# A change to a kernel

A Trainium2 kernel in raw Bass. Each change is traced through the code before it is run; then its result is given, and at the end why.

## The inputs

From the reference program:

~~~python
D_MODEL = 1024
BATCH = 1
SEQ = 256
DEPTH = 2
GRID_W = 64
CTX_LEN = 256
NA_HEADS = 8
NA_HEAD_DIM = 64
NA_WIDTH = NA_HEADS * NA_HEAD_DIM
NA_KR_MAX = 8
NA_KC = 16
SC_WIDTH = D_MODEL - NA_WIDTH
SC_CONV_W = 3
IN_WIDTH = 3 * NA_WIDTH + 3 * SC_WIDTH
CONF_CONV_W = 31
N_EXPERTS = 16
N_GROUPS = 4
EXPERTS_PER_GROUP = N_EXPERTS // N_GROUPS
TOP_K = 2
EXPERT_FF = 512
N_EVEN = (DEPTH + 1) // 2
N_ODD = DEPTH // 2
EPS = 1e-6
kernel_name = "hybrid_natten_shortconv_conformer_grouped_moe_dit"
SPLITS = [NA_WIDTH, 2 * NA_WIDTH, 3 * NA_WIDTH, 3 * NA_WIDTH + SC_WIDTH, 3 * NA_WIDTH + 2 * SC_WIDTH]
_drawn_inputs = setup_inputs
def setup_inputs(seed: int = 0) -> dict:
    key = jax.random.key(seed)
    ks = iter(jax.random.split(key, 32))
    nrm = lambda shape, s: jax.random.normal(next(ks), shape, jnp.float32) * s
    d = D_MODEL
    return {
        "x": nrm((BATCH, SEQ, d), 1.0),
        "c": nrm((BATCH, d), 1.0),
        "ctx": nrm((BATCH, CTX_LEN, d), 1.0),
        "c_ctx": nrm((d,), 1.0),
        "norm1_g": 1.0 + nrm((DEPTH, d), 0.02),
        "norm2_g": 1.0 + nrm((DEPTH, d), 0.02),
        "w_mod": nrm((DEPTH, d, 6 * d), 0.5 * d ** -0.5),
        "b_mod": nrm((DEPTH, 6 * d), 0.02),
        "na_w_in": nrm((N_EVEN, d, IN_WIDTH), d ** -0.5),
        "na_rpb": nrm((N_EVEN, NA_HEADS, 2 * NA_KR_MAX - 1, 2 * NA_KC - 1), 0.02),
        "sc_conv_w": nrm((N_EVEN, SC_CONV_W, SC_WIDTH), SC_CONV_W ** -0.5),
        "ab_w_out": nrm((N_EVEN, d, d), d ** -0.5),
        "cf_pw1_w": nrm((N_ODD, d, 2 * d), d ** -0.5),
        "cf_pw1_b": nrm((N_ODD, 2 * d), 0.02),
        "cf_dw_w": nrm((N_ODD, CONF_CONV_W, d), CONF_CONV_W ** -0.5),
        "cf_dw_b": nrm((N_ODD, d), 0.02),
        "cf_ln_g": 1.0 + nrm((N_ODD, d), 0.02),
        "cf_ln_b": nrm((N_ODD, d), 0.02),
        "cf_pw2_w": nrm((N_ODD, d, d), d ** -0.5),
        "cf_pw2_b": nrm((N_ODD, d), 0.02),
        "router_w": nrm((d, N_EXPERTS), d ** -0.5),
        "router_b": nrm((N_EXPERTS,), 0.01),
        "moe_w1": nrm((DEPTH, N_EXPERTS, d, EXPERT_FF), d ** -0.5),
        "moe_w3": nrm((DEPTH, N_EXPERTS, d, EXPERT_FF), d ** -0.5),
        "moe_w2": nrm((DEPTH, N_EXPERTS, EXPERT_FF, d), EXPERT_FF ** -0.5),
        "final_g": 1.0 + nrm((d,), 0.02),
    }
def setup_inputs(seed=0):
    import zlib
    import numpy as np
    out = dict(_drawn_inputs(seed))
    spreads = {}
    factors = {'na_rpb': 64.0,
     'cf_pw1_b': 5.407,
     'cf_ln_g': 16.992,
     'cf_ln_b': 7.218,
     'cf_pw2_b': 13.894,
     'final_g': 8.093}
    for name, (base, spread) in spreads.items():
        noise = np.random.default_rng([zlib.crc32(name.encode()), seed]).standard_normal(out[name].shape)
        drawn = base * np.exp(spread * noise) if base else spread * noise
        out[name] = __import__('jax').numpy.asarray(drawn.astype(out[name].dtype))
    for name, factor in factors.items():
        out[name] = (out[name] * factor).astype(out[name].dtype)
    return out
~~~

## The kernel

This version passes the check below. Parts that the changes do not touch are left out, as marked.

~~~python
from contextlib import ExitStack
import concourse.bass as bass
from concourse import mybir
F32 = mybir.dt.float32
F32R = mybir.dt.float32r
I32 = mybir.dt.int32
ALU = mybir.AluOpType
ACT = mybir.ActivationFunctionType
AX = mybir.AxisListType
P = 128
D = 1024
KC = D // P
# ... lines 13 to 18 left out
HEADS = 8
DH = 64
# ... lines 21 to 27 left out
PER_GROUP = EXPERTS // GROUPS
FF = 512
FC = FF // P
# ... lines 31 to 34 left out
UNIT = 1024
RAW = 8
SPL = 6
BLOCK = 256
DENSE = 2
# ... lines 40 to 45 stand in the diff
C_SLOT = C_ROW + TILES * P
C_MASK = C_SLOT + TILES
# ... lines 48 to 50 left out
C_STACK = C_OFF + PER_GROUP ** 2
C_TOK = C_STACK + QUAD
C_N = C_TOK + NT
R_C, R_CC, R_G, R_B, R_CONV, R_PW1, R_DWB, R_LNG, R_LNB = 0, 8, 16, 24, 40, 52, 68, 76, 84
R_N = 92
R_EARLY = R_CONV
# ... lines 57 to 60 left out
BA, BB, BC, BY, BT, BX = (0, 2), (1, 3), 3, 4, 6, 7
# ... lines 62 to 68 left out
def first_stream():
    out = []
    def mod(v):
        out.extend(("mod", v, k) for k in range(KC))
    def w(name, c0, width):
        for c in range(c0, c0 + width, BLOCK):
            out.extend(("w", name, c, h) for h in range(DENSE))
    def among(name_cols, mods_, per):
        m = [("mod", v, k) for v in mods_ for k in range(KC)]
        first = len(out)
        for name, c0, width in name_cols:
            w(name, c0, width)
        units = out[first:]
        del out[first:]
        for i, u in enumerate(units):
            here = int((i + 1) * per) - int(i * per)
            out.extend(m[:here])
            del m[:here]
            out.append(u)
        out.extend(m)
    mod(0)
# ... lines 90 to 101 stand in the diff
        pw1.extend(("w", "pw1", c, h) for h in range(DENSE))
        pw1.extend(("w", "pw1", D + c, h) for h in range(DENSE))
        pw2.extend(("w", "pw2", c, h) for h in range(DENSE))
    mod = lambda v: [("mod", v, k) for k in range(KC)]
    return mod(8) + pw1 + pw2[:SPL] + mod(9) + mod(10) + pw2[SPL:] + mod(11)
FIRST = first_stream()
SECOND = second_stream()
SECOND_U = len(FIRST) + GROUPS * W_GROUP
MOD_AT = [base + i for base, stream in ((0, FIRST), (SECOND_U, SECOND)) for i, u in enumerate(stream) if by_tensor(u)]
def tensor_count(u):
    return sum(m <= u for m in MOD_AT)
def done_count(u):
    return u + 1 - tensor_count(u)
W_IN = sum(u[0] == "w" and u[1] == "in" for u in FIRST)
W_FIRST = sum(u[0] == "w" for u in FIRST)
# ... lines 117 to 120 left out
SECOND_AT = [SECOND_U + i for i, u in enumerate(SECOND) if not by_tensor(u)]
assert W_GROUP % RAW == 0 and W_GROUP % SPL == 0
PER = {
# ... lines 124 to 147 left out
class Turn:
    def __init__(self, L, g, sems, spill=None, spill_raw=None, after=None):
        self.L, self.g, self.sems, self.spill, self.spill_raw, self.after = L, g, sems, spill, spill_raw, after or {}
    def wait(self, eng, name, k):
        if name in self.after:
            eng.wait_ge(self.sems[name], self.after[name] + k)
            return
        per, base = (f(self.L) for f in PER[name])
        if self.spill is None:
            eng.wait_ge(self.sems[name], self.g * per + (base + k))
        elif k <= 0:
            eng.wait_ge(self.sems[name], GROUPS * per + base + k)
        else:
            eng.wait_ge(self.spill[name], k)
    def sem(self, name):
        return (self.sems if self.spill is None else self.spill)[name]
    def loaded(self, eng, j):
        u = MOE_U[self.L] + j
        if self.spill is None:
            eng.wait_ge(self.sems["raw_in"][u % RAW], self.g * (16 * W_GROUP // RAW) + 16 * (u // RAW + 1))
        else:
            eng.wait_ge(self.spill_raw[u % RAW], 16 * (j // RAW + 1))
    def loaded_sem(self, j):
        u = MOE_U[self.L] + j
        return (self.sems["raw_in"] if self.spill is None else self.spill_raw)[u % RAW]
def program(nc, x, c, ctx, c_ctx, norm1_g, norm2_g, w_mod, b_mod, na_w_in, na_rpb, sc_conv_w, ab_w_out,
            cf_pw1_w, cf_pw1_b, cf_dw_w, cf_dw_b, cf_ln_g, cf_ln_b, cf_pw2_w, cf_pw2_b, router_w, router_b,
            moe_w1, moe_w3, moe_w2, final_g, consts, bias_scratch, mod_scratch, tok_scratch0, tok_scratch1, y_scratch0, y_scratch1, out):
    with ExitStack() as stack:
        def sb(name, shape, dt=F32):
            return stack.enter_context(nc.sbuf_tensor(name, shape, dt))
        def sem(name):
            return stack.enter_context(nc.semaphore(name))
        raw = sb("raw", [P, RAW, UNIT])
# ... lines 182 to 193 left out
        ones = sb("ones", [P, P])
# ... lines 195 to 201 left out
        pair = sb("pair", [P, KC, QUAD])
# ... lines 203 to 205 left out
        def at(name, shape, kb, dt=F32, base=None):
            n = 4
            for s in shape[1:]:
                n *= s
            where = (arena if base is None else base) + int(kb * 1024)
            assert base is not None or int(kb * 1024) + n <= room, (name, kb, room)
            return nc.alloc_sbuf_tensor_at(name, shape, dt, offset=where)
        hThi = at("hThi", [P, 2, KC, SEQ], 0, F32R)
        hTlo = at("hTlo", [P, 2, KC, SEQ], 16, F32R)
        hx = at("hx", [P, NT, D], 32)
# ... lines 216 to 227 stand in the diff
        klo = at("klo", [P, 4, SEQ + CTX], 24, F32R)
        qhi = at("qhi", [P, 4, SEQ], 48, F32R)
# ... lines 230 to 236 left out
        bias = at("bias", [P, HEADS, NT, SEQ], 2 * D * 4 / 1024, base=mods_at)
# ... lines 238 to 243 left out
        xglo = at("xglo", [P, KC, P], 20, F32R)
        silu = at("silu", [P, 2, FF], 24)
# ... lines 246 to 251 stand in the diff
        pick = at("pick", [P, NT, PICKS * P], 8)
        spread_of = at("spread_of", [P, PER_GROUP, SEQ], 46, F32R)
# ... lines 254 to 290 left out
        ps = stack.enter_context(nc.psum_tensor("ps", [P, 8, HALF], F32))
# ... lines 292 to 299 left out
        raw_in = [sem(f"raw_in{i}") for i in range(RAW)]
        w_rounded = sem("w_rounded")
        unit_done = sem("unit_done")
        tensor_unit = sem("tensor_unit")
        w_used = sem("w_used")
# ... lines 305 to 310 stand in the diff
        ones_set = sem("ones_set")
        rows_T = sem("rows_T")
# ... lines 313 to 321 left out
        early_rest = sem("early_rest")
# ... lines 323 to 337 left out
        rpb_out = sem("rpb_out")
        bias_in = [sem(f"bias_in{h}") for h in range(HEADS)]
# ... lines 340 to 371 left out
        hidT_rounded = sem("hidT_rounded")
# ... lines 373 to 395 left out
        spill_raw = [sem(f"spill_raw_in{i}") for i in range(RAW)]
        sems = {"w_rounded": w_rounded, "w_used": w_used, "unit_done": unit_done, "xg_rounded": xg_rounded,
                "xg_rest": xg_rest, "silu_set": silu_set, "hid_set": hid_set, "hid_T": hid_T,
                "hidT_rounded": hidT_rounded, "hidT_rest": hidT_rest, "y_scaled": y_scaled, "y_rounded": y_rounded,
                "y_rest": y_rest, "scattered": scattered, "x_added": x_added, "raw_in": raw_in,
# ... lines 401 to 404 left out
        def wide_turn(i):
            return Turn(1, GROUPS - 1 + i, sems, after={n: v + i * ONE_WIDE[n] for n, v in AFTER_LOOP.items()})
# ... lines 407 to 412 left out
        def dense(tile, n, h=None):
# ... lines 414 to 419 stand in the diff
            which, value = TILE_END[n]
# ... lines 421 to 423 left out
        def _(eng):
            def free(u):
                if u >= RAW:
                    last = u - RAW
                    if last in MOD_AT:
                        eng.wait_ge(tensor_unit, tensor_count(last))
                    else:
                        eng.wait_ge(unit_done, done_count(last))
            def load_dense(stream, u0):
                for i, unit in enumerate(stream):
                    u = u0 + i
                    free(u)
                    if unit[0] == "mod":
                        _, v, k = unit
                        layer, v = divmod(v, 6)
                        eng.dma_start(raw[:, u % RAW, :], w_mod[layer, k * P:(k + 1) * P, v * D:(v + 1) * D]) \
                           .then_inc(raw_in[u % RAW], 16)
                    else:
                        _, name, c0, h = unit
                        eng.dma_start(dense(raw, u), w_dram[name][:, 4 * h:4 * h + 4, c0:c0 + BLOCK]) \
                           .then_inc(raw_in[u % RAW], 16)
            order = expert_order()
            def load_turn(tn, first):
                for j in range(W_GROUP):
                    slot = (MOE_U[tn.L] + j) % RAW
                    tn.wait(eng, "unit_done", j - RAW + 1)
                    if j < RAW and MOE_U[tn.L] + j - RAW in MOD_AT:
                        eng.wait_ge(tensor_unit, tensor_count(MOE_U[tn.L] + j - RAW))
# ... lines 452 to 465 left out
            def load_spill():
# ... lines 467 to 469 left out
                with eng.If(over > 0):
                    tn = spill_turn()
                    load_turn(tn, group * PER_GROUP)
                    tn.wait(eng, "unit_done", W_GROUP)
# ... lines 474 to 476 left out
            def load_ordered():
# ... lines 478 to 483 left out
                with eng.If(over > 0):
                    tn = wide_turn(1)
                    load_turn(tn, first)
                    tn.wait(eng, "unit_done", W_GROUP)
# ... lines 488 to 496 left out
            def replicate(ch):
# ... lines 498 to 500 left out
                for s in range(SHIFTS // 2):
                    for g in range(SHIFTS):
                        eng.dma_start(urep[s * QUAD:(s + 1) * QUAD, ch % 3, g, :],
                                      uT[g * QUAD:(g + 1) * QUAD, ch, s:s + REP]).then_inc(rep_in[ch % 3], 16)
# ... lines 505 to 516 left out
        def _(eng):
# ... lines 518 to 653 left out
        def _(eng):
            A = nc.scalar
            def round_dense(u, n):
                eng.wait_ge(raw_in[u % RAW], 16 * (u // RAW + 1))
                if n >= SPL:
                    eng.wait_ge(w_used, n - SPL + 1)
                A.copy(whi[:, n % SPL, :], raw[:, u % RAW, :]).then_inc(w_rounded, 1)
            def round_turn(tn, j):
                tn.loaded(eng, j)
                tn.wait(eng, "w_used", j - SPL + 1)
                A.copy(whi[:, (MOE_W[tn.L] + j) % SPL, :], raw[:, (MOE_U[tn.L] + j) % RAW, :]).then_inc(tn.sem("w_rounded"), 1)
# ... lines 665 to 688 left out
            A.copy(cols[:, 16:R_EARLY], ps[:, 4, 16:R_EARLY]).then_inc(cols_set, 1)
            first_row = lambda r: r - R_EARLY
            for r, n, src in ((R_CONV, 12, sc_conv_w[0].rearrange("t (k p) -> (t k) p", p=P)),
# ... lines 692 to 695 left out
                eng.dma_start(stage[first_row(r):first_row(r) + n, :], src).then_inc(rows_in, 16)
            table(ACT.Sqrt)
            eng.wait_ge(tensor_unit, KC)
            A.copy(early_rows[:, 0, :], ps[:, 0, 0:QW]).then_inc(rows_copied, 1)
            eng.wait_ge(rows_T, 2)
            A.copy(cols[:, R_EARLY:R_N], ps[:, 5, 0:R_N - R_EARLY]).then_inc(cols_set, 1)
# ... lines 702 to 717 left out
            A.copy(early_rows[:, 1, :], ps[:, 1, 0:QW]).then_inc(rows_copied, 1)
# ... lines 719 to 733 left out
            for n in range(4):
                tile_done(eng, n)
                A.copy(kT[:, n, :], ps[:, n % 4, :]).then_inc(proj_taken, 1)
                if n % 2 == 1:
                    round_upto(6 + n + 1)
            for n in range(8):
                blk, tile = n // 4, n % 4
                tile_done(eng, 4 + n)
                A.copy(vv[:, tile, blk * BLOCK:(blk + 1) * BLOCK], ps[:, n % 4, 0:BLOCK]).then_inc(proj_taken, 1)
                if n % 4 == 3:
                    round_upto(10 + 2 * (blk + 1))
            eng.wait_ge(proj_taken, 4)
            for hp in range(4):
                A.copy(khi[:, hp, :], kT[:, hp, :]).then_inc(k_rounded, 1)
            for n in range(4):
                tile_done(eng, 12 + n)
                A.mul(qhi[:, n, :], ps[:, n % 4, 0:SEQ], float(DH) ** -0.5).then_inc(proj_taken, 1)
                if n % 2 == 1:
                    round_upto(14 + n + 1)
            for n in range(4):
                tile_done(eng, 16 + n)
                A.copy(gcT[:, n, :], ps[:, n % 4, 0:SEQ]).then_inc(proj_taken, 1)
# ... lines 756 to 766 left out
            for n in range(4):
                eng.wait_ge(b_set, n + 1)
                A.copy(catHi[:, 4 + n, :], gated[:, n, :]).then_inc(b_rounded, 1)
            for n in range(1, 16 + 2):
                if 2 <= n < 16:
                    exp_of(n)
                if 1 <= n <= 16:
# ... lines 774 to 779 left out
                    A.copy(probT[:, m % 4], ps[:, m % 2, :].rearrange("p (k n) -> p k n", k=4)).then_inc(probT_set, 1)
                if n >= 2 and (n - 2) % 4 == 3:
                    hp = (n - 2) // 4
                    eng.wait_ge(attended, 2 * (hp + 1))
                    A.copy(catHi[:, hp, :], ps[:, 2 + hp % 2, 0:SEQ]).then_inc(a_rounded, 1)
            round_upto(len(dense_units))
            def gate_copy(tn):
                tn.wait(eng, "spread_T", 1)
                A.copy(gate_of[:], ps[:, BX, GATES:GATES + PER_GROUP]).then_inc(tn.sem("spread_set"), 1)
            def spread_copy(tn, a):
                tn.wait(eng, "spread_T", 2 + a)
                A.copy(spread_of[:, 2 * a:2 * a + 2, :].rearrange("p e n -> p (e n)"), ps[:, BX, :]).then_inc(tn.sem("spread_set"), 1)
            def experts(L):
# ... lines 793 to 795 left out
                for t in range(NT):
                    for a in range(2):
                        n = 8 + 8 * L + 2 * t + a
                        eng.wait_ge(h_T, n + 1)
                        A.copy(hTr[:, 4 * a:4 * a + 4, t * P:(t + 1) * P],
# ... lines 801 to 803 left out
                def silu_of(tn, e):
                    tn.wait(eng, "w_used", W13[e] + 4)
# ... lines 806 to 812 stand in the diff
                def y_round_halves(tn):
                    for a in range(2):
                        cut = slice(a * HALF, (a + 1) * HALF)
                        tn.wait(eng, "y_scaled", a + 1)
                        A.copy(yhi[:, cut], yg[:, cut]).then_inc(tn.sem("y_rounded"), 1)
                def xg_copy(done):
                    for a in range(2):
                        A.copy(xghi[:, 4 * a:4 * a + 4, :], ps[:, a, :].rearrange("p (k n) -> p k n", k=4)).then_inc(done, 1)
# ... lines 821 to 823 left out
                def turn(tn, first=HEAD, ahead=HEAD):
                    for j in range(first, W_GROUP):
# ... lines 826 to 835 stand in the diff
                        xg_round(tn.g, 1)
                def wide_xg_round(tn, i, e):
                    tn.wait(eng, "gathered", e + i)
                    for a in range(2):
                        A.copy((xghi, xg2hi)[e % 2][:, 4 * a:4 * a + 4, :],
                               ps[:, WIDE_XG[e] + a, :].rearrange("p (k n) -> p k n", k=4)).then_inc(tn.sem("xg_rounded"), 1)
                def wide_y_round(tn, e):
                    if e < PER_GROUP - 1:
                        tn.wait(eng, "y_scaled", e + 1)
                        A.copy(y_hi[e][:], yg[:]).then_inc(tn.sem("y_rounded"), 1)
                        return
                    for a in range(2):
                        cut = slice(a * HALF, (a + 1) * HALF)
                        tn.wait(eng, "y_scaled", e + 1 + a)
                        A.copy(y_hi[e][:, cut], yg[:, cut]).then_inc(tn.sem("y_rounded"), 1)
                def wide(i):
# ... lines 852 to 855 left out
                    for j in range(W_GROUP):
# ... lines 857 to 860 left out
                            y_round(Turn(L, GROUPS - 1, sems))
# ... lines 862 to 875 stand in the diff
                early = HEAD - L
# ... lines 877 to 882 left out
                A.copy(posB[:], ps[:, BT, 0:SEQ]).then_inc(route_act, 1)
# ... lines 884 to 925 left out
            A.copy(wq[:].rearrange("p k t -> p (k t)"), ps[:, 5, 0:D // QUAD * STEPS]).then_inc(cols_set, 1)
# ... lines 927 to 950 left out
            for q in range(4):
# ... lines 952 to 956 left out
                A.copy(sThi[:, 2 * q:2 * q + 2, :], sT[:, 2 * q:2 * q + 2, :]).then_inc(s_rounded, 1)
# ... lines 958 to 963 left out
        def _(eng):
# ... lines 965 to 970 left out
            def rest_dense(u, n):
                eng.wait_ge(w_rounded, n + 1)
# ... lines 973 to 987 stand in the diff
                row = mrow[:, v % 2, :]
                sums = V.tensor_tensor(row, ps[:, bank, 0:QW], bmr[:, (v - 2) % 4 if v < 6 else v - 6, :], ALU.add)
                if v in GAINS:
                    link(sums)
                    sums = V.scalar_tensor_tensor(out=row, in0=row, scalar=1.0, in1=gnr[:, GAINS.index(v), :], op0=ALU.add, op1=ALU.mult)
                sums.then_inc(mod_row, 1)
# ... lines 994 to 1019 left out
            for b in range(2):
                half = ps[:, 2, 2 * b * P:2 * (b + 1) * P].rearrange("p (h q r) -> p q h r", h=2, q=4)[:, :, :, 0:2]
# ... lines 1022 to 1029 left out
            def early_remainder(k):
                eng.wait_ge(early_h, k + 1)
                V.tensor_tensor(hTlo[:, 0, k, :], xT[0][:, k, :], hThi[:, 0, k, :], ALU.subtract).then_inc(early_rest, 1)
                eng.wait_ge(early_ctx, k + 1)
                V.tensor_tensor(hTlo[:, 1, k, :], xT[1][:, k, :], hThi[:, 1, k, :], ALU.subtract).then_inc(early_rest, 1)
# ... lines 1035 to 1045 left out
            for hp in range(4):
                eng.wait_ge(k_rounded, hp + 1)
                V.tensor_tensor(klo[:, hp, :], kT[:, hp, :], khi[:, hp, :], ALU.subtract).then_inc(k_rest, 1)
            for n in range(4):
                eng.wait_ge(proj_taken, 12 + n + 1)
                V.scalar_tensor_tensor(out=qlo[:, n, :], in0=ps[:, n % 4, 0:SEQ], scalar=float(DH) ** -0.5, in1=qhi[:, n, :],
                                       op0=ALU.mult, op1=ALU.subtract).then_inc(q_rest, 1)
# ... lines 1053 to 1137 left out
            def experts(L):
# ... lines 1139 to 1230 left out
                def rest_turn(tn, j):
                    n = MOE_W[L] + j
                    tn.wait(eng, "w_rounded", j + 1)
                    V.tensor_tensor(wlo[:, n % SPL, :], raw[:, (MOE_U[L] + j) % RAW, :], whi[:, n % SPL, :],
                                    ALU.subtract).then_inc(tn.sem("unit_done"), 1)
                def spill_remainder(tn):
                    for a in range(2):
                        tn.wait(eng, "xg_rounded", a + 1)
                        V.tensor_tensor(xglo[:, 4 * a:4 * a + 4, :], ps[:, a, :].rearrange("p (k n) -> p k n", k=4),
                                        xghi[:, 4 * a:4 * a + 4, :], ALU.subtract).then_inc(tn.sem("xg_rest"), 1)
                def y_free(g):
                    eng.wait_ge(y_put, g * 16 + (80 * L + 16))
                def y_halves(tn):
# ... lines 1244 to 1246 left out
                    for a in range(2):
                        V.tensor_tensor(yg[:, cuts[a]], ps[:, BY + a, :], g2[:, cuts[a]], ALU.mult).then_inc(tn.sem("y_scaled"), 1)
                    for a in range(2):
                        tn.wait(eng, "y_rounded", a + 1)
                        V.tensor_tensor(ylo[:, cuts[a]], yg[:, cuts[a]], yhi[:, cuts[a]], ALU.subtract).then_inc(tn.sem("y_rest"), 1)
                def xg_remainder(g, ahead=0):
                    for a in range(2):
                        eng.wait_ge(xg_rounded, g * 2 + (8 * L + 1 + a + 2 * ahead))
                        V.tensor_tensor(xglo[:, 4 * a:4 * a + 4, :], ps[:, a, :].rearrange("p (k n) -> p k n", k=4),
                                        xghi[:, 4 * a:4 * a + 4, :], ALU.subtract).then_inc(xg_rest, 1)
# ... lines 1257 to 1262 left out
                def y_remainder(tn):
                    tn.wait(eng, "y_rounded", 1)
                    V.tensor_tensor(ylo[:], yg[:], yhi[:], ALU.subtract).then_inc(tn.sem("y_rest"), 1)
                def x_add(tn, i, bank=BX):
                    t, half = i // 2, i % 2
# ... lines 1268 to 1272 left out
                def hid_mul(tn, e):
                    tn.wait(eng, "silu_set", e + 1)
                    tn.wait(eng, "w_used", W13[e] + 8)
                    if tn.after:
# ... lines 1277 to 1282 left out
                        gate = gspill[:, e:e + 1]
                    V.scalar_tensor_tensor(out=hid[:], in0=silu[:, e % 2, :], scalar=gate, in1=ps[:, BB[e % 2], :],
# ... lines 1285 to 1291 stand in the diff
                    both = rt[:, GSEL:GATE + 1].rearrange("p a t (g e) -> p (a t) g e", g=GROUPS)
                    each = pairs[:, 0, 0:4, :].rearrange("p q (g e) -> p q g e", g=GROUPS)
# ... lines 1294 to 1309 left out
                def turn(tn, first=HEAD, ahead=HEAD, prepare=False):
                    looped = tn.spill is None
                    for j in range(first, W_GROUP):
# ... lines 1313 to 1317 left out
                            if j == 5:
                                y_scale(tn)
# ... lines 1320 to 1326 stand in the diff
                            link(set_spread(cst[:, at_:at_ + 1]))
                            eng.wait_ge(y_back, 16 * (L + 1))
# ... lines 1329 to 1335 stand in the diff
                        xg_remainder(tn.g, 1)
                g2 = (g2keep[:], mods[:, 5 * D:6 * D])[L]
                mod_filled(eng, 6 * L + 5)
                def wide_xg_rest(tn, i, e):
                    for a in range(2):
                        tn.wait(eng, "xg_rounded", 2 * (e - 1 + i) + a + 1)
                        V.tensor_tensor((xglo, xg2lo)[e % 2][:, 4 * a:4 * a + 4, :],
                                        ps[:, WIDE_XG[e] + a, :].rearrange("p (k n) -> p k n", k=4),
                                        (xghi, xg2hi)[e % 2][:, 4 * a:4 * a + 4, :], ALU.subtract).then_inc(tn.sem("xg_rest"), 1)
                def wide_y_scale(tn, e):
                    tn.wait(eng, "w_used", WIDE_Y[e])
                    tn.wait(eng, "y_rest", e)
                    if e < PER_GROUP - 1:
                        V.tensor_tensor(yg[:].rearrange("p (a n) -> p a n", a=2), ps[:, WIDE_BY[e]:WIDE_BY[e] + 2, :],
                                        g2.rearrange("p (a n) -> p a n", a=2), ALU.mult).then_inc(tn.sem("y_scaled"), 1)
                        return
                    for a in range(2):
                        cut = slice(a * HALF, (a + 1) * HALF)
                        V.tensor_tensor(yg[:, cut], ps[:, WIDE_BY[e] + a, :], g2[:, cut], ALU.mult).then_inc(tn.sem("y_scaled"), 1)
                def wide_y_rest(tn, e):
                    if e < PER_GROUP - 1:
                        tn.wait(eng, "y_rounded", e + 1)
                        V.tensor_tensor(y_lo[e][:], yg[:], y_hi[e][:], ALU.subtract).then_inc(tn.sem("y_rest"), 1)
                        return
                    for a in range(2):
                        cut = slice(a * HALF, (a + 1) * HALF)
                        tn.wait(eng, "y_rounded", e + 1 + a)
                        V.tensor_tensor(y_lo[e][:, cut], yg[:, cut], y_hi[e][:, cut], ALU.subtract).then_inc(tn.sem("y_rest"), 1)
                def wide(i):
# ... lines 1365 to 1376 left out
                    for j in range(W_GROUP):
# ... lines 1378 to 1384 left out
                        for e in range(PER_GROUP):
                            if j == W13[e] + 8 + 5:
# ... lines 1387 to 1393 stand in the diff
                            if j == WIDE_Y[e] + 5:
# ... lines 1395 to 1397 left out
                        if i == 0:
                            for k in range(4):
# ... lines 1400 to 1406 stand in the diff
                    for k in range(4):
# ... lines 1408 to 1478 left out
            for t in range(NT):
                rest_second(t + 1)
                for a in range(2):
                    n = 12 + 2 * t + a
                    eng.wait_ge(hT_rounded, n - 8 + 1)
                    hi = fThi[:, 4 * a:4 * a + 4, t * P:(t + 1) * P]
                    lo = fTlo[:, 4 * a:4 * a + 4, t * P:(t + 1) * P]
                    V.tensor_tensor(lo, ps[:, 2 * t + a, :].rearrange("p (k n) -> p k n", k=4), hi, ALU.subtract).then_inc(hT_rest, 1)
# ... lines 1487 to 1524 left out
            for q in range(4):
                eng.wait_ge(s_rounded, q + 1)
                V.tensor_tensor(sTlo[:, 2 * q:2 * q + 2, :], sT[:, 2 * q:2 * q + 2, :], sThi[:, 2 * q:2 * q + 2, :],
                                ALU.subtract).then_inc(s_rest, 1)
# ... lines 1529 to 1550 left out
        def _(eng):
            T = nc.tensor
            def three(dst, lhi, llo, rhi, rlo, first, last):
                T.matmul(dst, lhi, rhi, start=first, stop=False)
                T.matmul(dst, llo, rhi, start=False, stop=False)
                return T.matmul(dst, lhi, rlo, start=False, stop=last)
            mod_units = [(base + i, unit[1], unit[2]) for base, stream in ((0, FIRST), (SECOND_U, SECOND))
                         for i, unit in enumerate(stream) if by_tensor(unit)]
            def mod_unit(bank):
                u, v, k = mod_units.pop(0)
                eng.wait_ge(raw_in[u % RAW], 16 * (u // RAW + 1))
# ... lines 1562 to 1565 left out
            def mods_before(u, most=None):
                while mod_units and mod_units[0][0] < u and most != 0:
                    v, k = mod_units[0][1:]
                    if k == 0 and v >= 4:
                        eng.wait_ge(mod_row, v - 3)
# ... lines 1571 to 1575 left out
            T.transpose(ps[:, 4, 0:R_EARLY], early[:], cst[0:R_EARLY, C_ID:C_ID + R_EARLY]).then_inc(rows_T, 1)
# ... lines 1577 to 1584 left out
            T.transpose(ps[:, 5, 0:R_N - R_EARLY], stage[:], cst[0:R_N - R_EARLY, C_ID:C_ID + R_N - R_EARLY]).then_inc(rows_T, 1)
# ... lines 1586 to 1609 left out
            w_unit = [u for u, unit in enumerate(FIRST) if unit[0] == "w"] + SECOND_AT
            def have(n):
                u = w_unit[n]
                mods_before(u)
                eng.wait_ge(unit_done, done_count(u))
            def wpart(n0, k, part, c0, width):
                tile = (whi, wlo)[part]
                return dense(tile, n0 + k // 4)[:, k % 4, c0:c0 + width]
            def finish(ins, last):
                ins.then_inc(w_used if last else proj, 1)
                nproj[0] += 1
            def xc(k, part):
# ... lines 1622 to 1630 stand in the diff
                    if width_tok > HALF // 2:
                        dst = dst.rearrange("p (a n) -> p a n", a=2)
                    for k in range(KC):
                        T.matmul(dst, wpart(n0, k, 0, m * P, P), acts(k, 0), start=(k == 0), stop=False)
                        i2 = T.matmul(dst, wpart(n0, k, 1, m * P, P), acts(k, 0), start=False, stop=False)
                        i3 = T.matmul(dst, wpart(n0, k, 0, m * P, P), acts(k, 1), start=False, stop=(k == KC - 1))
                        if m == 1 and k == 3:
                            i3.then_inc(w_used, 1)
                        if k % 4 == 1 and n0 + 4 < W_IN:
                            mods_before(w_unit[n0 + 4], 1)
                    finish(i3, m == 1)
                nw[0] += DENSE
            def block_right(acts, tiles, banks, free):
                n0 = nw[0]
                have(n0 + 1)
                for i, t in enumerate(tiles):
                    free(nproj[0])
                    dst = ps[:, banks[nproj[0] % len(banks)], 0:BLOCK]
                    for k in range(KC):
                        T.matmul(dst, acts(k, 0, t), wpart(n0, k, 0, 0, BLOCK), start=(k == 0), stop=False)
                        T.matmul(dst, acts(k, 0, t), wpart(n0, k, 1, 0, BLOCK), start=False, stop=False)
                        i3 = T.matmul(dst, acts(k, 1, t), wpart(n0, k, 0, 0, BLOCK), start=False, stop=(k == KC - 1))
                        if i == len(tiles) - 1 and k == 3:
                            i3.then_inc(w_used, 1)
                        if n0 < W_IN and k == 1 and len(tiles) == 4:
                            mods_before(w_unit[n0 + 4], 1)
# ... lines 1657 to 1664 left out
            n0 = nw[0]
            for k in range(KC):
                if k % 4 == 0:
                    have(n0 + k // 4)
                eng.wait_ge(early_rest, 2 * (k + 1))
# ... lines 1670 to 1693 left out
            def score(n):
                hp, lo, t = n // 4, n % 2 * DH, n // 2 % 2
# ... lines 1696 to 1701 left out
            def attend(n):
# ... lines 1703 to 1706 left out
                for q in range(4):
                    for m in (n, n + 1):
                        h, lo = 2 * hp + m % 2, m % 2 * DH
# ... lines 1710 to 1779 left out
            def experts(L):
# ... lines 1781 to 1853 left out
                def scatter(tn, i, bank=None, halves=False):
                    t, half = i // 2, i % 2
# ... lines 1856 to 1871 left out
                def turn(tn, prepare=False, ahead=True):
                    looped = tn.spill is None
                    for j in range(W_GROUP):
# ... lines 1875 to 1883 left out
                        for ee in range(PER_GROUP):
                            if j == HID_T[ee]:
# ... lines 1886 to 1892 left out
                        tn.wait(eng, "unit_done", j + 1)
                        if name == "w2":
                            if q == 0:
# ... lines 1896 to 1902 stand in the diff
                            bank = (BA if name == "w1" else BB)[e % 2]
                            for k in range(2):
                                cut = slice(k * FF, (k + 1) * FF)
                                ins = three(ps[:, bank, :], xghi[:, 2 * q + k, :], xglo[:, 2 * q + k, :],
# ... lines 1907 to 1920 left out
                def wide_scatter(tn, e):
                    tn.wait(eng, "y_rest", e + 1)
                    for i in range(4):
                        t, half = i // 2, i % 2
# ... lines 1925 to 1933 left out
                def wide(i):
# ... lines 1935 to 1942 left out
                    for j in range(W_GROUP):
# ... lines 1944 to 1960 left out
                        for ee in range(PER_GROUP):
                            if j == HID_T[ee]:
# ... lines 1963 to 1969 left out
                        tn.wait(eng, "unit_done", j + 1)
                        if name == "w2":
                            if q == 0:
                                tn.wait(eng, "hidT_rest", e + 1)
                                if e:
# ... lines 1975 to 1981 stand in the diff
                                tn.wait(eng, "xg_rest", 2 * (e + i))
                            bank = (BA if name == "w1" else BB)[e % 2]
                            for k in range(2):
                                cut = slice(k * FF, (k + 1) * FF)
                                ins = three(ps[:, bank, :], (xghi, xg2hi)[e % 2][:, 2 * q + k, :], (xglo, xg2lo)[e % 2][:, 2 * q + k, :],
# ... lines 1987 to 2048 left out
            for j in range(4):
                if j == 2:
                    eng.wait_ge(mod_row, 7)
                    eng.wait_ge(cols_set, 4)
                for part_i in range(2):
                    for m in range(2):
                        dst = ps[:, 2 * j + m, part_i * SEQ:(part_i + 1) * SEQ]
                        for k in range(KC):
                            if m == 0 and k % 4 == 0:
                                if j == 0 and part_i == 0:
                                    eng.wait_ge(hT_rest, 3 + k // 4)
                                eng.wait_ge(unit_done, done_count(SECOND_AT[done_n - SECOND_W + k // 4]))
# ... lines 2061 to 2082 left out
            for b in range(4):
                eng.wait_ge(unit_done, done_count(SECOND_AT[done_n - SECOND_W + 1]))
                for t in range(NT):
# ... lines 2086 to 2088 left out
                    for k in range(KC):
                        if npj == 0 and k % 2 == 0:
                            if k:
                                mods_before(SECOND_U + SECOND.index(("mod", 11, 0)), 1)
# ... lines 2093 to 2099 left out
                        if npj == 1 and k == 3:
                            mods_before(SECOND_U + SECOND.index(("mod", 11, 0)), 1)
                    ins.then_inc(w_used if t == NT - 1 else proj, 1)
                    npj += 1
# ... lines 2104 to 2110 stand in the diff
WIDE_SPREAD = [28, 36]
GATES = 16
# ... lines 2113 to 2118 left out
WIDE_BY = [BY, BY, BY, 0]
LAST_BANKS = [2, 3, BX, BT]
GAINS = (4, 7, 10)
SUM_AFTER = {13: 2, 21: 3}
def mod_bank(v):
    return 6 + v % 2 if v < 7 else BY + v % 2
# ... lines 2125 to 2128 left out
    for per, blocks in ((2, 2), (4, 2), (2, 2), (2, 2), (2, 2), (2, 2), (2, 4), (2, 8), (2, 4)):
        for _ in range(blocks):
# ... lines 2131 to 2142 left out
def shape_constants():
# ... lines 2144 to 2156 left out
    k[:, C_STACK:C_STACK + QUAD] = np.tile(np.eye(QUAD), (P // QUAD, 1))
# ... lines 2158 to 2182 left out
~~~

## The check

Each version is built for the chip and then run in the instruction-level simulator with its race detector on. The run must end, and the outputs must be finite and agree with the reference within bounds. A version can fail by a data race, a semaphore race, a deadlock, NaN or inf, wrong values, a read of memory that it has not written, or a refusal by the build. The simulator fills memory that was never written with NaN and refuses most reads of bytes that still belong to an earlier tile. The race detector takes semaphore waits and drains, with what follows from them, as order. Queue order serves between TensorE's matmuls and transposes, except in the row-tile case below; on another engine it does not order a compute instruction's write after an earlier compute instruction's read, whatever the distance. It also counts as data races, when nothing orders them, two engines on one PSUM bank and 32-partition quadrant, reads included; two matmuls from different row tiles of one tiling mode into one bank and quadrant; and two Pool instructions in which different Q7 cores both read or both write the same 16 partitions, the cores being counted from each operand's start partition. A wait on an engine's compute instruction covers its earlier compute instructions. Most reads of SBUF or PSUM bytes last written under another tensor's name are refused, padding included.

## Change 1, to the kernel above

~~~diff
--- before.py
+++ after.py
@@ -40,6 +40,7 @@
 W_EXPERT = 12
 W_GROUP = PER_GROUP * W_EXPERT
 MODS = 12
+SUMMED = range(2, 5)
 QUAD = 32
 QW = D // 4
 C_ID, C_TRI, C_ROW = 0, P, 2 * P
@@ -90,12 +91,12 @@
     mod(1)
     w("in", NA, NA)
     among([("in", 2 * NA, NA), ("in", 0, NA), ("in", 3 * NA + SC, SC), ("in", 3 * NA + 2 * SC, SC), ("in", 3 * NA, SC)],
-          range(2, 5), 1)
+          SUMMED, 1.2)
     among([("out", 0, D)], (5, 6), 2)
     mod(7)
     return out
 def by_tensor(unit):
-    return unit[0] == "mod"
+    return unit[0] == "mod" and unit[1] not in SUMMED
 def second_stream():
     pw1, pw2 = [], []
     for c in range(0, D, BLOCK):
@@ -216,12 +217,13 @@
         hc = at("hc", [P, NT, D], 40)
         ctxt = at("ctxt", [P, NT, D], 52)
         early = at("early", [R_EARLY, P], 0)
-        stage = at("stage", [R_N - R_EARLY, P], 69)
+        stage = at("stage", [R_N - R_EARLY, P], 68.625)
         early_rows = at("early_rows", [P, 2, QW], 20)
         smod = at("smod", [P, 2 * KC, 2], 68.5)
         xT = (at("xT", [P, KC, SEQ], 60), at("ctxT", [P, KC, SEQ], 0, base=mods_at))
         dwsort = at("dwsort", [STEPS, SHIFTS * D], 8, base=mods_at)
         rpbt = at("rpbt", [HEADS * 7, P], 68)
+        mod_acc = at("mod_acc", [P, D], 69.15625)
         kT = at("kT", [P, 4, SEQ + CTX], 32)
         vv = at("vv", [P, 4, NA], 40)
         khi = at("khi", [P, 4, SEQ + CTX], 8, F32R)
@@ -246,6 +248,8 @@
         hid = at("hid", [P, FF], 28)
         hidThi = at("hidThi", [P, FC, P], 30, F32R)
         hidTlo = at("hidTlo", [P, FC, P], 32, F32R)
+        last_hidT = (at("lastThi", [P, FC, P], 46, F32R), at("lastTlo", [P, FC, P], 48, F32R))
+        wide_hidT = (at("wideThi", [P, FC, P], 68, F32R), at("wideTlo", [P, FC, P], 70, F32R))
         yg = at("yg", [P, D], 34)
         yhi = at("yhi", [P, D], 38, F32R)
         ylo = at("ylo", [P, D], 42, F32R)
@@ -305,6 +309,7 @@
         mod_bias_in = sem("mod_bias_in")
         rows_clear = sem("rows_clear")
         mod_row = sem("mod_row")
+        mod_summed = sem("mod_summed")
         mod_out = [sem("mod_out0"), sem("mod_out1")]
         mod_in = [sem(f"mod_in{i}") for i in range(4)]
         final_in = sem("final_in")
@@ -414,6 +419,8 @@
             return tile[:, n % (RAW if tile is raw else SPL), :].rearrange("p (k n) -> p k n", k=KC // DENSE)
         def mod_filled(eng, v):
             eng.wait_ge(mod_in[v % 4], 16 * ((v + 2) // 4))
+        def hidden_T(tn, e):
+            return (hidThi, hidTlo) if e < PER_GROUP - 1 else wide_hidT if tn.after else last_hidT
         def moe_slot(tile, n):
             return tile[:, n % (RAW if tile is raw else SPL), :]
         def tile_done(eng, n):
@@ -806,7 +813,7 @@
                     A.activation(silu[:, e % 2, :], ps[:, BA[e % 2], :], ACT.Silu).then_inc(tn.sem("silu_set"), 1)
                 def hidT_round(tn, e):
                     tn.wait(eng, "hid_T", e + 1)
-                    A.copy(hidThi[:], ps[:, BT, :].rearrange("p (k n) -> p k n", k=4)).then_inc(tn.sem("hidT_rounded"), 1)
+                    A.copy(hidden_T(tn, e)[0][:], ps[:, BT, :].rearrange("p (k n) -> p k n", k=4)).then_inc(tn.sem("hidT_rounded"), 1)
                 def y_round(tn):
                     tn.wait(eng, "y_scaled", 1)
                     A.copy(yhi[:], yg[:]).then_inc(tn.sem("y_rounded"), 1)
@@ -826,10 +833,9 @@
                         for e in range(PER_GROUP):
                             if j == W13[e] + 4 + 5:
                                 silu_of(tn, e)
-                            if j == HID_T[e] + 6:
+                            if j == HID_ROUND[e]:
                                 hidT_round(tn, e)
                         round_turn(tn, j)
-                    hidT_round(tn, PER_GROUP - 1)
                     for j in range(W_GROUP, W_GROUP + ahead):
                         round_turn(tn, j)
                     if ahead:
@@ -862,14 +868,13 @@
                         for e in range(PER_GROUP):
                             if j == W13[e] + 4 + 5:
                                 silu_of(tn, e)
-                            if j == HID_T[e] + 6:
+                            if j == HID_ROUND[e]:
                                 hidT_round(tn, e)
                             if e and j == WIDE_GATHER[e] + 4 + e // 2 * 2:
                                 wide_xg_round(tn, i, e)
                             if j == WIDE_Y[e] + 8:
                                 wide_y_round(tn, e)
                         round_turn(tn, j)
-                    hidT_round(tn, PER_GROUP - 1)
                     for e in range(2, PER_GROUP):
                         wide_y_round(tn, e)
                 start = Turn(L, 0, sems)
@@ -973,15 +978,32 @@
                 V.tensor_tensor(wlo[:, n % SPL, :], raw[:, u % RAW, :], whi[:, n % SPL, :], ALU.subtract).then_inc(unit_done, 1)
             todo = [u for u, unit in enumerate(FIRST) if not by_tensor(unit)]
             nw = [0]
+            def mod_add(u):
+                _, v, k = FIRST[u]
+                eng.wait_ge(raw_in[u % RAW], 16 * (u // RAW + 1))
+                if k == 0 and v > SUMMED[0]:
+                    eng.wait_ge(mod_summed, v - SUMMED[0])
+                if k == 0:
+                    V.tensor_scalar(mod_acc[:], raw[:, u % RAW, :], pair[:, k, 0:1], None, ALU.mult).then_inc(unit_done, 1)
+                else:
+                    eng.wait_ge(unit_done, done_count(FIRST.index(("mod", v, k - 1))))
+                    V.scalar_tensor_tensor(out=mod_acc[:], in0=raw[:, u % RAW, :], scalar=pair[:, k, 0:1], in1=mod_acc[:],
+                                           op0=ALU.mult, op1=ALU.add).then_inc(unit_done, 1)
             def upto(k):
                 while nw[0] < k:
+                    if FIRST[todo[0]][0] == "mod":
+                        mod_add(todo.pop(0))
+                        continue
                     rest_dense(todo.pop(0), nw[0])
                     nw[0] += 1
                     if nw[0] - 1 in SUM_AFTER:
                         mod_sum(SUM_AFTER[nw[0] - 1])
             def mod_sum(v):
                 bank = mod_bank(v)
-                eng.wait_ge(tensor_unit, KC * (v + 1))
+                if v in SUMMED:
+                    eng.wait_ge(mod_summed, v - SUMMED[0] + 1)
+                else:
+                    eng.wait_ge(tensor_unit, KC * (v + 1 - len(SUMMED)))
                 eng.wait_ge(mod_bias_in, 16 * (4 if v < 6 else 5))
                 if v >= 4:
                     eng.wait_ge(mod_out[v % 2], 16 * (v // 2 - 1))
@@ -1285,7 +1307,8 @@
                                            op0=ALU.mult, op1=ALU.mult).then_inc(tn.sem("hid_set"), 1)
                 def hidT_remainder(tn, e):
                     tn.wait(eng, "hidT_rounded", e + 1)
-                    V.tensor_tensor(hidTlo[:], ps[:, BT, :].rearrange("p (k n) -> p k n", k=4), hidThi[:], ALU.subtract) \
+                    hi, lo = hidden_T(tn, e)
+                    V.tensor_tensor(lo[:], ps[:, BT, :].rearrange("p (k n) -> p k n", k=4), hi[:], ALU.subtract) \
                      .then_inc(tn.sem("hidT_rest"), 1)
                 def wide_select():
                     RR0, RR1 = rt[:, RR, 0, :], rt[:, RR, 1, :]
@@ -1320,7 +1343,7 @@
                         for e in range(PER_GROUP):
                             if j == W13[e] + 8 + 5:
                                 hid_mul(tn, e)
-                            if j == HID_T[e] + 6:
+                            if j == HID_ROUND[e]:
                                 hidT_remainder(tn, e)
                         if looped and not ahead and j == BACK:
                             at_ = tn.g + C_SLOT
@@ -1329,7 +1352,6 @@
                             for t in range(NT):
                                 link(V.tensor_tensor(xres[:, t, :], xres[:, t, :], yback[:, t, :], ALU.add))
                         rest_turn(tn, j)
-                    hidT_remainder(tn, PER_GROUP - 1)
                     for j in range(W_GROUP, W_GROUP + ahead):
                         rest_turn(tn, j)
                     if ahead:
@@ -1387,7 +1409,7 @@
                                 if e == 0:
                                     tn.wait(eng, "spread_set", 1)
                                 hid_mul(tn, e)
-                            if j == HID_T[e] + 6:
+                            if j == HID_ROUND[e]:
                                 hidT_remainder(tn, e)
                             if e and j == WIDE_GATHER[e] + 4 + e // 2 * 2:
                                 wide_xg_rest(tn, i, e)
@@ -1400,7 +1422,6 @@
                                 if j == SCATTER[k] + 6:
                                     x_add(last, k)
                         rest_turn(tn, j)
-                    hidT_remainder(tn, PER_GROUP - 1)
                     for e in range(2, PER_GROUP):
                         wide_y_scale(tn, e)
                         wide_y_rest(tn, e)
@@ -1622,9 +1643,21 @@
                 return (hThi, hTlo)[part][:, :, k, :]
             def xonly(k, part):
                 return (hThi, hTlo)[part][:, 0, k, :]
+            to_sum = list(SUMMED)
+            def sum_mods(n):
+                while to_sum and FIRST.index(("mod", to_sum[0], KC - 1)) < w_unit[n]:
+                    v = to_sum.pop(0)
+                    eng.wait_ge(unit_done, done_count(FIRST.index(("mod", v, KC - 1))))
+                    if v >= 4:
+                        eng.wait_ge(mod_row, v - 3)
+                    for q in range(4):
+                        ins = T.matmul(ps[q * QUAD:(q + 1) * QUAD, mod_bank(v), 0:QW], ones[:, 0:QUAD],
+                                       mod_acc[:, q * QW:(q + 1) * QW], start=True, stop=True)
+                    ins.then_inc(mod_summed, 1)
             def block_left(acts, width_tok, banks, free):
                 n0 = nw[0]
                 have(n0 + 1)
+                sum_mods(n0 + 1)
                 for m in range(2):
                     free(nproj[0])
                     dst = ps[:, banks[nproj[0] % len(banks)], 0:width_tok]
@@ -1896,7 +1929,7 @@
                                 tn.wait(eng, "hidT_rest", e + 1)
                             for half in range(2):
                                 cut = slice(half * HALF, (half + 1) * HALF)
-                                ins = three(ps[:, BY + half, :], hidThi[:, q, :], hidTlo[:, q, :],
+                                ins = three(ps[:, BY + half, :], hidden_T(tn, e)[0][:, q, :], hidden_T(tn, e)[1][:, q, :],
                                             moe_slot(whi, n)[:, cut], moe_slot(wlo, n)[:, cut],
                                             e == 0 and q == 0, e == PER_GROUP - 1 and q == 3)
                         else:
@@ -1975,7 +2008,7 @@
                                     tn.wait(eng, "y_scaled", min(e, 2))
                             for half in range(2):
                                 cut = slice(half * HALF, (half + 1) * HALF)
-                                ins = three(ps[:, WIDE_BY[e] + half, :], hidThi[:, q, :], hidTlo[:, q, :],
+                                ins = three(ps[:, WIDE_BY[e] + half, :], hidden_T(tn, e)[0][:, q, :], hidden_T(tn, e)[1][:, q, :],
                                             moe_slot(whi, n)[:, cut], moe_slot(wlo, n)[:, cut], q == 0, q == 3)
                         else:
                             if name == "w1" and q == 0 and (e or i):
@@ -2104,7 +2137,8 @@
                 done_n += DENSE
             experts(1)
 W13 = [expert_order().index((e, "w1")) * 4 for e in range(PER_GROUP)]
-HID_T = [12, 20, 32, 44]
+HID_T = [12, 20, 32, 42]
+HID_ROUND = [18, 26, 38, 47]
 SCATTER = [10, 13, 16, 19]
 XG_AT = 2
 WIDE_PREFIX = 28
~~~

### Trace

**Step 1. The hunks in order.**
- `SUMMED = range(2, 5)`: modulation vectors 2, 3 and 4.
- `first_stream` interleaves them at 1.2 mods per weight unit instead of 1. `by_tensor` excludes them, so `MOD_AT`, `tensor_count`, `done_count` and `todo` change.
- SBUF: `stage` moves from 69 to 68.625 KB. `mod_acc` is new, [P, D], at 69.15625 KB.
- SBUF: `last_hidT` at 46 and 48 KB and `wide_hidT` at 68 and 70 KB are new.
- New semaphore `mod_summed`; new helper `hidden_T`.
- ScalarE: `hidT_round` uses `hidden_T`; `HID_ROUND` replaces `HID_T + 6`; the trailing calls go.
- VectorE: `mod_add`, `upto` and `mod_sum` change; `hidT_remainder` uses `hidden_T`; the trailing calls go.
- TensorE: `sum_mods` is called once, in `block_left`; the w2 matmuls use `hidden_T`.
- `HID_T[3]` goes from 44 to 42; `HID_ROUND = [18, 26, 38, 47]`.

**Step 2. Addresses of the early buffers.** `rpbt` takes 512 B from 68 KB, ending at 68.5. `smod` is 16·2·4 = 128 B, ending at 68.625. `stage` takes 512 B from there, ending at 69.125. `mod_acc` begins at 69.15625 and takes 4096 B, ending at 73.15625. `xT[0]` ends at 68. These printed ranges are disjoint. The value of `room` is in a left-out line, so the total cannot be formed. Nothing printed gives an overlap.

**Step 3. The new stream, by hand.** `mod(0)` and `mod(1)` take u = 0..15. `w("in", NA, NA)` gives two blocks of two units, u = 16..19, which are n = 0..3. `among` starts at u = 20 with 20 weight units and 24 mods. With `here = int((i + 1) * per) - int(i * per)` and per = 1.2:
- i=0: mod 20, weight 21 (n=4)
- i=1: mod 22, weight 23 (n=5)
- i=2: mod 24, weight 25 (n=6)
- i=3: mod 26, weight 27 (n=7)
- i=4: int(6.0) − int(4.8) = 2, mods 28 and 29, weight 30 (n=8)
- i=5: mod 31, weight 32 (n=9)
- i=6: mod 33, weight 34 (n=10)
- i=7: mod 35, weight 36 (n=11)

The eight mods of v=2 sit at 20, 22, 24, 26, 28, 29, 31, 33. So (mod, 2, 7) is u=33 and (mod, 3, 0) is u=35. The last trip, i=19, has mods 61 and 62 and weight 63 (n=23).

**Step 4. Does the count agree with the queue?** `done_count(36)` is 37 − 16 = 21. VectorE takes `todo` in stream order from u=16 and each unit raises `unit_done` once, so u=36 is its 21st. `free` uses the same count, so slot reuse is consistent. ScalarE's `dense_units` is built in a left-out line; whether it skips the summed mods is not visible.

**Step 5. Can `mod_add` and `sum_mods` wait on each other?** VectorE at u=35 has k=0 and v=3 > 2, so it runs `eng.wait_ge(mod_summed, v - SUMMED[0])`, a wait for 1. `mod_summed` is raised only by `ins.then_inc(mod_summed, 1)` in `sum_mods`. Its only added call is in `block_left`, after `have(n0 + 1)`.

Weight blocks advance by `nw[0] += DENSE`, that is by 2, so n0 is even.
- Block n0=8: `have(9)` waits for u=32, then `sum_mods(9)` tests 33 < `w_unit[9]` = 32. That is false, so nothing is summed. If this block or an earlier one is `block_right`, there is no call at all.
- Block n0=10: `have(11)` waits for `unit_done` ≥ 21. `sum_mods(11)`, which would find 33 < 36 and sum v=2, stands after that wait.

At that moment VectorE has done u=16..34, so `unit_done` is 19, and it stands at u=35 waiting for `mod_summed` ≥ 1. Unit 36 lies behind it on the same in-order queue. TensorE waits for unit 36 before the matmuls that would raise `mod_summed`. Neither can move.

**Step 6. Is there a way out?** `have` calls `mods_before`, which pops only `by_tensor` units, and v=2 is no longer one. `upto` pops `todo[0]` strictly, so u=36 cannot pass u=35. Nothing else in the printed code raises `unit_done` during this phase: the expert turns come later. `w_unit` selects `unit[0] == "w"`, so n=11 is u=36 whatever `by_tensor` says. The cycle depends on no timing.

**Step 7. The other two vectors.** v=3 ends at u=48 and v=4 starts at u=50. Weight n=17 is u=49 and n=18 is u=52. Block n0=16 has `have(17)` on u=49, before the blocked u=50, and `sum_mods(17)` finds 48 < 49. That pair would proceed. v=4 ends at 62, before n=23 at 63, and no later summed vector waits. Only the v=2 to v=3 handoff falls inside a block. At the old rate of one per unit, v=2 would end at 34, n=11 would be 35 and v=3 would start at 36, so the handoff would have fallen between blocks.

**Step 8. Operands of the sum.** `ones[:, 0:QUAD]` is [128, 32] and `mod_acc` slices are [128, 256] fp32. Each output starts on partition 0, 32, 64 or 96 and takes 1 KiB of one bank, within the one-bank limit that the Trainium skill gives in "PSUM — Partial Sum Buffer". The scalar `pair[:, k, 0:1]` is a [P, 1] fp32 operand, legal on VectorE. What column 0 holds is set in left-out lines. The `mod_acc` read-modify-write waits on `unit_done` of the previous k, which orders it.

**Step 9. The hidden transposes.** `last_hidT` covers 46..50 KB, the same bytes as `spread_of` (4·256·4 = 4 KB at 46). `spread_copy` waits `spread_T`, a TensorE signal in the later wide turn, after the earlier turn's w2 reads. For e=3, rounding at j=47 still comes before `rest_turn(tn, 47)`, while the w2 matmul of e=3 waits on `hidT_rest`. TensorE's transpose at j=42 takes the output of `hid_mul`, which VectorE reaches for e=3 at j=45, after unit 44; up to there VectorE and ScalarE need `w_used` only up to 40, and TensorE has given 42, so no cycle appears here. Other tenants of 68..72 KB are in left-out lines.

**Step 10. Weighing.** The cycle of step 5 lies in the first layer's input projection, before any expert code, and holds on every schedule. The unseen places (`room`, `dense_units`, column 0 of `pair`) could only add another fault. The forecast is that VectorE at unit 35 and TensorE in `have(11)` wait on each other for ever.

Verdict before the run: it deadlocks (chance of passing: 4 in 100).

### Result

The version deadlocked.

~~~text
DeadlockException: Deadlock detected!
simulate(): machine quiescent with 7 timeline(s) still parked — deadlock:
  Core 0: DVE waits for PE, PE waits for DVE.
  The program has branches, so an instruction said to be still to come may never run.
  Core 0: DVE is stuck at I-4317 (TensorScalarPtr, kernel.py:987): mod_summed (Sem122) is 0 and must be >= 1. PE I-7008 (Matmult, kernel.py:1654) would add 1, but comes 4 instructions after I-7004, where PE is stuck; 2 more instructions would add to it.
  Core 0: PE is stuck at I-7004 (EventSemaphore, just before kernel.py:1654): unit_done (Sem116) is 19 and must be >= 21. DVE I-4317 (TensorScalarPtr, kernel.py:987) would add 1, but DVE is stuck at it; 348 more instructions would add to it.
  Core 0: SP is stuck at I-217 (DMACopy, kernel.py:450): unit_done (Sem116) is 19 and must be >= 20. DVE I-4317 (TensorScalarPtr, kernel.py:987) would add 1, but DVE is stuck at it; 348 more instructions would add to it.
  Core 0: ACT is stuck at I-2325 (EventSemaphore, just before kernel.py:667): raw_in3 (Sem110) is 80 and must be >= 96. SP I-217 (DMACopy, kernel.py:450) would add 16, but SP is stuck at it; 49 more instructions would add to it.
  Core 0: PL is stuck at I-1961 (DMACopy, kernel.py:539): mod_row (Sem121) is 0 and must be >= 1. DVE I-4335 (TensorTensor, kernel.py:1011) would add 1, but comes 11 instructions after I-4317, where DVE is stuck; 9 more instructions would add to it.
~~~

## Trying a fix

Step 5 found it: DVE's `mod_summed` wait, 0 of 1, is unit 35; PE's `unit_done` wait, 19 of 21, is `have(11)` for unit 36. Summing before `have` needs only unit 33, a count of 18, already reached, and keeps the 1.2 rate.

~~~diff
--- before.py
+++ after.py
@@ -1657,6 +1657,6 @@
             def block_left(acts, width_tok, banks, free):
                 n0 = nw[0]
+                sum_mods(n0 + 1)
                 have(n0 + 1)
-                sum_mods(n0 + 1)
                 for m in range(2):
                     free(nproj[0])
~~~

Block 10 now sums vector 2 at a count of 18, so unit 35 can start and unit 36 follows. Blocks 16 and 22 sum after units 48 and 62, both ahead of the weights that `have` awaits, and `mod_row` reaches 1 after weight 13. No count or address changes. The risk is a second fault, hidden until now, in the tenants of `mod_acc`, `last_hidT` or `wide_hidT`, or in the expert turns. Chance of passing: 77 in 100.

The patched version failed with a data race.

~~~text
RaceCondition: Single-core race (core 0)
WRITE(catHi_72) without proper synchronization with prior op READ(mod_acc_62) which is PE instruction #771, but this WRITE is only synchronized with PE instructions through #746.
Prior Instruction I-7333 :  PE Matmult wait:S[mod_row]>=1 out=[dt.float32@ps_set+3072:[[4096, 32], [1, 256]]] in=[dt.float32@mod_acc_62_set:[[1024, 128], [1, 256]], dt.float32@ones_set:[[128, 128], [1, 32]]] start_tensor_calc=True stop_tensor_calc=True tile_size=(128, 32) tile_position=(0, 0) 
Current Instruction I-2371 : ACT TensorCopy wait:S[b_set]>=1 out=[dt.float32r@catHi_72_set+1024:[[2048, 128], [1, 256]]] in=[dt.float32@gated_77_set:[[1024, 128], [1, 256]]]  update:S[b_rounded]++1
~~~

### A second try, on top of the first

The first fault is gone: PE instruction 771, a read of `mod_acc` into bank 6, is the sum of vector 4, so the handoffs of vectors 2 and 3 passed. A second fault shows. `mod_acc`, placed by the change at 69.15625 KB, shares bytes with `catHi`. ACT writes `catHi[:, 4, :]` (offset 1024) after `b_set` reaches 1, which orders it only behind PE 746. Vector 4 ends at unit 62 and is summed in block 22, before weight 23 at unit 63. A repair has to put the write after that sum. `mod_summed` is raised once per vector, so ACT must see 3. One wait before the first `catHi` copy covers the later ACT writes too. Moving `mod_acc` would need a free range, which the printed lines do not give.

~~~diff
--- before.py
+++ after.py
@@ -772,4 +772,5 @@
             exp_of(0)
             exp_of(1)
+            eng.wait_ge(mod_summed, len(SUMMED))
             for n in range(4):
                 eng.wait_ge(b_set, n + 1)
~~~

A count of 3 comes from the last matmul of vector 4's sum, so it orders every `mod_acc` read before the copy. The failed run had already executed that sum when the first copy began, while `b_rounded` was 0, so the wait should close no cycle. The remaining risk is another tile over `mod_acc` in left-out lines, written by VectorE or Pool, or a fault in the new hidden-transpose buffers. Chance of passing: 72 in 100.

The patched version passed the check.

The passing run confirms both edits: the swap had already removed the deadlock, and the wait orders `catHi` behind the `mod_acc` reads. It cures the faults and keeps the 1.2 rate. The second forecast says "had already executed that sum"; the message showed only its first matmul (`tile_position=(0, 0)`). The patched version was not run on a chip.

## Why change 1 failed

The rule for the deadlock comes from code and message: each engine passes its waits in program order, so a signal must not stand behind a wait that needs it. Before the change vectors 2 to 4 were `by_tensor` units, summed by TensorE itself, and `have` called `mods_before` ahead of its own wait. The printed waits of VectorE for such a sum stood in `mod_sum`, which `SUM_AFTER` places after weights 13 and 21 for vectors 2 and 3; none stood between units 34 and 36.

A chip would hang too; the Trainium skill's "Debugging Trainium Hangs" lists unsatisfiable semaphore waits as a cause.

The runs showed a second fault. Where two tiles share bytes, every write of the later tile to those bytes has to be ordered after the earlier tile's last accesses to them, whichever engines do them. By the message, ScalarE's waits up to `b_set` ordered the copy only behind PE instructions through 746, and the sum's read is 771. Where `catHi` is placed and which engine raises `b_set` stand in left-out lines. Before the change there was no `mod_acc` for TensorE to read under `catHi`.

The trace in hindsight. The forecast of a deadlock was right. Step 5 decided it, resting on the stream in step 3, and both hold. Step 7 also recounts. The run of the first try does not test its order, since there the sums stood before `have`.

Step 2 compared `mod_acc` only with the printed early buffers, and step 9 left the other tenants of 68 to 72 KB open. The second fault lay there: `catHi` shares bytes with `mod_acc`. Step 10 did not list it among the unseen places, though it did allow for another fault. Step 9 is wrong that the other tenants of 68 to 72 KB are in left-out lines, and step 2's last sentence is wrong beyond its early buffers: `wide_hidT`, printed at 68 to 72 KB, shares bytes with `rpbt`, `smod`, `stage` and `mod_acc`. What step 9 says of where `spread_T` is raised also rests on left-out lines.

The pass of the patched version settles what steps 2, 4 and 8 left open for this check: the build accepted the placement, the rounding order ran to the end, and the outputs that use the sums from column 0 of `pair` agree with the reference. It also found no race in the hidden-transpose buffers of step 9.

To carry over. When one engine's in-order stream of units gains a wait on another engine, list the unit positions and check that the other engine's signal does not stand behind a wait for the waiting unit or a later one in that same stream, especially where a block waits for its last unit first. When the change also adds a buffer, list the other tiles on its bytes and check that every write of a later tile to the shared bytes is ordered after the earlier tile's last accesses to them.
